# A change to a kernel

A Trainium2 kernel in raw Bass. Each change is traced through the code before it is run; then its result is given, and at the end why.

## The inputs

From the reference program:

~~~python
D_MODEL = 1024
BATCH = 1
SEQ = 256
DEPTH = 2
N_DENSE = (DEPTH + 1) // 2
N_MOE = DEPTH // 2
MLA_HEADS = 8
MLA_NOPE = 64
MLA_ROPE = 32
MLA_QK = MLA_NOPE + MLA_ROPE
MLA_V = 64
MLA_Q_RANK = D_MODEL // 4
MLA_KV_RANK = D_MODEL // 4
ROPE_BASE = 10000.0
Q_BLOCK = 128
GLA_HEADS = 4
GLA_DK = 64
GLA_DV = 128
GLA_GATE_RANK = 16
GLA_TAU = 16.0
GLA_CHUNK = 16
POOL_WINDOWS = (2, 4, 8, 16)
POOL_GROUP = 128
POOL_WIDTH = 4 * POOL_GROUP
N_BRANCH = 3
BRANCH_WIDTH = 512
D_FF = 2816
N_EXPERTS = 8
TOP_K = 2
D_EXPERT = 1408
EPS = 1e-6
IN_SPLITS = (MLA_Q_RANK, MLA_KV_RANK, MLA_ROPE,
             GLA_HEADS * GLA_DK, GLA_HEADS * GLA_DK, GLA_HEADS * GLA_DV, GLA_GATE_RANK, GLA_HEADS * GLA_DV,
             POOL_WIDTH, N_BRANCH * D_MODEL)
D_IN = sum(IN_SPLITS)
kernel_name = 'hybrid_mla_gla_pool_gated_moe'
_drawn_inputs = setup_inputs
def setup_inputs(seed: int = 0) -> dict:
    key = jax.random.key(seed)
    ks = jax.random.split(key, 32)
    f32 = jnp.float32
    def w(k, shape, fan_in):
        return jax.random.normal(k, shape, f32) * fan_in ** -0.5
    def gain(k, shape):
        return 1.0 + 0.05 * jax.random.normal(k, shape, f32)
    x = jax.random.normal(ks[0], (BATCH, SEQ, D_MODEL), f32)
    offset = jax.random.randint(ks[1], (BATCH, 1), 0, 1024, dtype=jnp.int32)
    positions = jnp.arange(SEQ, dtype=jnp.int32)[None, :] + offset
    return {
        'x': x,
        'positions': positions,
        'g_mix': gain(ks[2], (DEPTH, D_MODEL)),
        'w_in': w(ks[3], (DEPTH, D_MODEL, D_IN), D_MODEL),
        'g_cq': gain(ks[4], (DEPTH, MLA_Q_RANK)),
        'w_uq': w(ks[5], (DEPTH, MLA_Q_RANK, MLA_HEADS * MLA_QK), MLA_Q_RANK),
        'g_ckv': gain(ks[6], (DEPTH, MLA_KV_RANK)),
        'w_ukv': w(ks[7], (DEPTH, MLA_KV_RANK, MLA_HEADS * (MLA_NOPE + MLA_V)), MLA_KV_RANK),
        'g_qk_q': gain(ks[8], (DEPTH, MLA_QK)),
        'g_qk_k': gain(ks[9], (DEPTH, MLA_QK)),
        'w_gla_gate_up': w(ks[10], (DEPTH, GLA_GATE_RANK, GLA_HEADS * GLA_DK), GLA_GATE_RANK),
        'b_gla_gate': 0.1 * jax.random.normal(ks[11], (DEPTH, GLA_HEADS * GLA_DK), f32),
        'g_gla_out': gain(ks[12], (DEPTH, GLA_DV)),
        'w_pool': w(ks[13], (DEPTH, len(POOL_WINDOWS), POOL_GROUP, POOL_GROUP), POOL_GROUP),
        'pool_scale': gain(ks[14], (DEPTH, POOL_WIDTH)),
        'w_branch': w(ks[15], (DEPTH, N_BRANCH, BRANCH_WIDTH, D_MODEL), BRANCH_WIDTH),
        'w_out': w(ks[16], (DEPTH, D_MODEL, D_MODEL), D_MODEL),
        'g_ffn': gain(ks[17], (DEPTH, D_MODEL)),
        'w_ffn_gate': w(ks[18], (N_DENSE, D_MODEL, D_FF), D_MODEL),
        'w_ffn_up': w(ks[19], (N_DENSE, D_MODEL, D_FF), D_MODEL),
        'w_ffn_down': w(ks[20], (N_DENSE, D_FF, D_MODEL), D_FF),
        'w_router': w(ks[21], (N_MOE, D_MODEL, N_EXPERTS), D_MODEL),
        'w_exp_gate': w(ks[22], (N_MOE, N_EXPERTS, D_MODEL, D_EXPERT), D_MODEL),
        'w_exp_up': w(ks[23], (N_MOE, N_EXPERTS, D_MODEL, D_EXPERT), D_MODEL),
        'w_exp_down': w(ks[24], (N_MOE, N_EXPERTS, D_EXPERT, D_MODEL), D_EXPERT),
    }
def setup_inputs(seed=0):
    import zlib
    import numpy as np
    out = dict(_drawn_inputs(seed))
    spreads = {}
    factors = {'g_cq': 3.548, 'g_ckv': 2.795, 'g_qk_q': 4.46, 'g_qk_k': 4.525}
    for name, (base, spread) in spreads.items():
        noise = np.random.default_rng([zlib.crc32(name.encode()), seed]).standard_normal(out[name].shape)
        drawn = base * np.exp(spread * noise) if base else spread * noise
        out[name] = __import__('jax').numpy.asarray(drawn.astype(out[name].dtype))
    for name, factor in factors.items():
        out[name] = (out[name] * factor).astype(out[name].dtype)
    return out
~~~

## The kernel

This version passes the check below. Parts that the changes do not touch are left out, as marked.

~~~python
import concourse.bass as bass
from concourse import mybir
from contextlib import ExitStack
import numpy as np
D, T, DEPTH, P = 1024, 256, 2, 128
KD = D // P
TT = T // P
H, NOPE, ROPE, DV = 8, 64, 32, 64
QK = NOPE + ROPE
HALF = ROPE // 2
RANK = D // 4
KR = RANK // P
# ... lines 13 to 19 left out
DFF, NE, DE = 2816, 8, 1408
# ... lines 21 to 35 left out
UNIT_LOADS = ["G0", "U0", "G1", "U1", "D0", "G2", "U2", "D1", "G3", "U3", "D2", "D3"]
NDENSE = DFF // UF
CAP = 96
# ... lines 39 to 44 stand in the diff
                17: [("tr", 2)], 19: [("gu", 3)], 20: [("tr", 3)]}
BATCHES = [(0, 2), (2, 3), (5, 3)]
BATCH_IN = {1: 1, 3: 2}
# ... lines 48 to 80 left out
    bank, n = AUX[key]
# ... lines 82 to 130 left out
    for L, name in USES:
# ... lines 132 to 138 left out
def hybrid_trunk(nc, A, out):
    F32, F32R, I32, U32, BF16 = (mybir.dt.float32, mybir.dt.float32r, mybir.dt.int32, mybir.dt.uint32,
                                 mybir.dt.bfloat16)
    ALU, ACT, AX = mybir.AluOpType, mybir.ActivationFunctionType, mybir.AxisListType
    ADD, SUB, MUL, MAX, MIN = ALU.add, ALU.subtract, ALU.mult, ALU.max, ALU.min
    ctx = ExitStack()
    with ctx:
        def sb(name, shape, dt=F32):
            return ctx.enter_context(nc.sbuf_tensor(name, shape, dt))
        def over(*wanted):
            with ExitStack() as tmp:
                return [tmp.enter_context(nc.sbuf_tensor(name, shape, dt)) for name, shape, dt in wanted]
        sems = {}
        def sem(name):
            if name not in sems:
                sems[name] = ctx.enter_context(nc.semaphore(name))
            return sems[name]
        ring = sb("ring", [P, NSLOT, SLOT])
        x_tok = sb("x_tok", [P, TT, D])
        hT, = over(("hT", [P, KD, T], F32))
# ... lines 159 to 196 left out
        _, yA_hi, yA_lo = over(("scr_low", [P, 2048], F32), ("yA_hi", [P, KB, T], F32R), ("yA_lo", [P, KB, T], F32R))
# ... lines 198 to 203 left out
        mg_hi, mg_lo = over(("mg_hi", [P, KD, T], F32R), ("mg_lo", [P, KD, T], F32R))
        _, yB_hi, yB_lo = over(("qk_low", [P, 2048], F32), ("yB_hi", [P, KB, T], F32R), ("yB_lo", [P, KB, T], F32R))
        y_parts = {0: (yA_hi, yA_lo), 2: (yB_hi, yB_lo), 1: (yA_hi, yA_lo)}
        psel, _, selT = over(("psel", [P, TT, NE, CAP], F32R), ("qk_mid", [P, 512], F32), ("selT", [P, NE, T], F32R))
# ... lines 208 to 211 left out
        y_tok = qk[:, 4 * T:8 * T].rearrange("p (a h c) -> p a h c", a=TT, h=GH)
        sg = ys[:, KB:2 * KB, :].rearrange("p k t -> p (k t)").rearrange("p (a c) -> p a c", a=TT)
        rqs = sb("rqs", [P, TT * H])
# ... lines 215 to 220 stand in the diff
        ones = sb("ones", [P, P])
        zb = sb("zb", [P, P], BF16)
        maskc = sb("maskc", [P, 3 * P])
        lower = sb("lower", [P, LEVELS - 2, T], mybir.dt.uint8)
        winf = sb("winf", [P, NG, PADW])
        grope = sb("grope", [P, 2, DEPTH, ROPE])
# ... lines 227 to 233 left out
        sloti = scr[:, PADW:PADW + CAP].bitcast(I32)
# ... lines 235 to 242 left out
        def inv_rms(w, a=None):
            return rns[:, 2 * w:2 * w + 2] if a is None else rns[:, 2 * w + a:2 * w + a + 1]
        def half_inv(L, a):
            x = 4 * DEPTH + 2 * L + a
            return rns[:, x:x + 1]
        def by_row(ap, n):
            return ap.unsqueeze(2).broadcast_to([P, TT, n])
        def every(ap, n):
            return ap.unsqueeze(1).broadcast_to([ap.shape[0], n, T])
# ... lines 252 to 257 left out
        hidf = big[:, 5120:5120 + 3 * T].rearrange("p (f t) -> p f t", f=3)
        sile = big[0:CAP, 4608:4608 + 2 * GB].rearrange("p (f t) -> p f t", f=2)
        hide = big[0:CAP, 5376:5376 + 2 * GB].rearrange("p (f t) -> p f t", f=2)
# ... lines 261 to 270 stand in the diff
        posf = scr[:, 5 * T + TT:5 * T + 2 * TT]
        wr = sb("wr", [P, KD, NE])
        rsm = sb("rsm", [P, 16])
        npi = sb("npi", [P, 1], I32)
        PS = ctx.enter_context(nc.psum_tensor("PS", [P, 8, 512], F32))
# ... lines 276 to 279 left out
        def use(L, name):
            b, n = USE[(L, name)]
            return PS[:, b, :], sem(f"bank_full{b}"), sem(f"bank_free{b}"), n
# ... lines 283 to 287 left out
        def expert_unit(n):
            return 1, n
# ... lines 290 to 318 left out
        def round_hi(act, u, j, kind, n):
            b, uses = half_buffer(u, j)
            i = j // 2
            act.wait_ge(sem(f"slot_full{i % NSLOT}"), 16 * (PER * n + filled(2 * kind + 1, i % NSLOT) + i // NSLOT + 1))
            if not isinstance(uses, int) or uses > 1:
                act.wait_ge(sem(f"split_used{b}"), uses - 1)
            words, w0 = half_words(j)
            act.activation(split_parts(u, j)[0], ring[:, i % NSLOT, w0:w0 + words], ACT.Copy)\
               .then_inc(sem(f"hi_ready{b}"), 1)
        def rest_lo(dve, u, j):
            b, _ = half_buffer(u, j)
            wait_hi(dve, u, j)
            words, w0 = half_words(j)
            hi, lo = split_parts(u, j)
            dve.tensor_tensor(lo, ring[:, (j // 2) % NSLOT, w0:w0 + words], hi.bitcast(F32), SUB).then_inc(sem(f"lo_ready{b}"), 1)
# ... lines 334 to 362 left out
        def _(sp):
# ... lines 364 to 452 left out
            def store(passes):
                for i in range(4):
                    a, c = divmod(i, 2)
                    b, n = aux_use(0, "scatter", NE, i)
                    sp.wait_ge(sem(f"aux_free{b}"), n + 1 if isinstance(passes, int) else AUX_USES[b] * passes)
# ... lines 458 to 469 left out
        def _(pe):
# ... lines 471 to 481 left out
            def evacuated(L, name):
                _, _, free, n = use(L, name)
                pe.wait_ge(free, n + 1)
# ... lines 485 to 496 left out
            def spread(w):
# ... lines 498 to 500 left out
                pe.matmul(PS[:, 6, 0:T], ones[:, :], rdiag, start=True, stop=True).then_inc(sem("rnb_full"), 1)
# ... lines 502 to 529 left out
            def token_after_token(L, name, dsts, fulls, x_hi=h_hi, x_lo=h_lo, k0=0, total=KD, between={}, source=None):
                cols = W_IN[name][1] if name in W_IN else 512
                per = PIECE_WORDS[name] // cols
                for a in range(TT):
                    for p in range(PIECES):
# ... lines 535 to 540 left out
                        for k in range(per):
                            kt = k0 + p * per + k
                            if source and kt % 4 == 0:
                                evacuated(L, f"{source}{a}{kt // 4}")
                            t = slice(a * P, (a + 1) * P)
                            for y, (xx, ww) in enumerate(((x_hi, hi), (x_lo, hi), (x_hi, lo))):
                                mm = pe.matmul(dsts[a], xx[:, kt, t], ww[:, k, :],
                                               start=(kt == 0 and y == 0 and (a == 0 or fulls[0] is not None)),
                                               stop=(kt == total - 1 and y == 2), skip_group_check=True)
# ... lines 550 to 553 left out
            def pair(L, name):
                bank, full = begin(L, name)
                by_pieces(L, name, [(full, [(bank[:, j * T:(j + 1) * T], j * P, P, None) for j in range(2)])])
# ... lines 557 to 562 stand in the diff
                bank, full = begin(-1, "par")
                pe.transpose(bank[:, 0:NPAR], ring[0:NPAR, NSLOT - 1, 0:P], ident[0:NPAR, 0:NPAR]).then_inc(full, 1)
            def mixer(L):
# ... lines 566 to 628 left out
                def gate(i):
# ... lines 630 to 632 left out
                    for a in range(TT):
                        if i % 2 == 0 and gate_no(L, i):
                            pe.wait_ge(sem(f"gate_free{a}"), gate_no(L, i))
                        groups.append((sem(f"gate_full{a}"), [(PS[:, 6 + a, :], 0, 512, a)]))
# ... lines 637 to 796 left out
            def dense(u, first=False):
# ... lines 798 to 854 left out
                if not first:
                    for a in range(TT):
                        for j in range(HALVES - NSPLIT, HALVES):
                            if a == 1 and j == HALVES - 1:
# ... lines 859 to 867 left out
                dense(i)
            mixer(1)
# ... lines 870 to 893 stand in the diff
            def gather(r, batch, k, wide):
                e0, ne = BATCHES[batch]
                for part, rows in enumerate((htok_hi, htok_lo)):
                    b, n = aux_use(r, "gather", batch, k, part)
                    wait_aux_free(pe, b, n)
                    pe.wait_ge(sem(("htok_hi_ready", "htok_lo_ready")[part]), 2 * TT if k + wide > KD // 2 else TT)
                    for i in range(wide):
                        for a in range(TT):
                            mm = pe.matmul(PS[:, 4 + b, i * ne * CAP:(i + 1) * ne * CAP], rows[:, a, (k + i) * P:(k + i + 1) * P],
                                           psel[:, a, e0:e0 + ne, :], start=(a == 0), stop=(a == TT - 1))
                    mm.then_inc(sem(f"aux_full{b}"), 1)
            def scatter(r, e, n, part):
                pe.wait_ge(sem("ye_lo_ready"), 2 * n + 2)
                for c in (2 * part, 2 * part + 1):
# ... lines 908 to 910 left out
                    rows, w = selT[0:CAP, e, a * P:(a + 1) * P], slice(d * 512, (d + 1) * 512)
                    pe.matmul(PS[:, 4 + b, :], rows, ye_hi[0:CAP, w], start=True, stop=False)
                    pe.matmul(PS[:, 4 + b, :], rows, ye_lo[0:CAP, w], start=False, stop=True).then_inc(sem(f"aux_full{b}"), 1)
            def turn(r, e, n, g):
# ... lines 915 to 918 left out
                for i in range(gn):
                    mm = pe.transpose(PS[:, 4 + b, i * CAP:(i + 1) * CAP], hide[:, g % 2, i * P:(i + 1) * P],
                                      ident[0:CAP, 0:CAP])
# ... lines 922 to 931 stand in the diff
                for c in (2 * part, 2 * part + 1):
                    b, uses = aux_use(r, "scatter", 0, c)
                    wait_aux_free(pe, b, uses)
                    for i in range(2):
                        for a in range(TT):
                            mm = pe.transpose(PS[0:CAP, 4 + b, i * T + a * P:i * T + (a + 1) * P],
                                              psel[:, a, 2 * c + i, :].bitcast(F32), ident[:, :])
                    mm.then_inc(sem(f"aux_full{b}"), 1)
            def expert(r, e, n):
# ... lines 941 to 952 left out
                for j in range(HALVES):
# ... lines 954 to 959 left out
                    if name[0] == "D":
# ... lines 961 to 963 left out
                        if name == "D0" and j % 2 == 0 and not (isinstance(n, int) and n == 0):
                            pe.wait_ge(sem("ye_lo_ready"), 2 * n)
                        for x in range(gn):
                            t, c = divmod((j % 2) * gn + x, 2)
                            t += g0
                            w = slice(x * 512, (x + 1) * 512)
                            mm = three(PS[0:CAP, 6 + c, :], hdT_hi[:, t, :], hdT_lo[:, t, :], hi[:, w], lo[:, w],
                                       t == 0, t == FT - 1)
                    else:
                        up = name[0] == "U"
                        if j % 2 == 0 and not up and (g >= 2 or not (isinstance(n, int) and n == 0)):
                            pe.wait_ge(sem("hide_ready"), len(GROUPS) * n + g - 1)
                        for k in range(KD // 2):
                            kt = (j % 2) * KD // 2 + k
# ... lines 978 to 984 stand in the diff
                            turn(r, e, n, x)
                        elif what == "scatter" and e == 0:
                            prepare(r, x)
                        elif what == "scatter":
                            scatter(r, e - 1, n - 1, x)
                        elif what == "gather":
# ... lines 991 to 996 stand in the diff
                for e in range(NE):
                    expert(r, e, n + e)
                for part in range(2):
                    scatter(r, NE - 1, n + NE - 1, part)
# ... lines 1001 to 1009 left out
        def _(pool):
# ... lines 1011 to 1040 left out
            pool.iota(sloti[:, :], pattern=[[1, CAP]], base=0, channel_multiplier=0).then_inc(sem("iotas"), 1)
            for L in range(DEPTH):
# ... lines 1043 to 1067 left out
                for g, w in enumerate(WINDOWS):
# ... lines 1069 to 1071 left out
                    pool.tensor_tensor(u[:, g, PADW:W], win[:, PADW:W], u[:, g, PADW:W], SUB).then_inc(sem("pooled"), 1)
# ... lines 1073 to 1083 left out
        def _(act):
            rows = ring[:, NSLOT - 1, 0:P]
            act.dma_start(gain, A["g_mix"][0:1, :].broadcast_to([P, D])).then_inc(sem("gain_in"), 16)
# ... lines 1087 to 1093 left out
            act.dma_start(wr[:, :, :], A["w_router"][0].rearrange("(k p) e -> p k e", p=P)).then_inc(sem("router_in"), 16)
# ... lines 1095 to 1105 left out
            def split(L, name, pieces=range(PIECES)):
                s, r = slot_of(L, name)
                act.wait_ge(sem(f"slot_full{s}"), 16 * r)
                for p in pieces:
                    piece_done(act, L, name, p)
                    raw, hi, _ = piece_of(L, name, p)
                    act.activation(hi, raw, ACT.Copy).then_inc(sem("m_hi_ready"), 1)
            FIRST, LAST = range(PIECES - 1), [PIECES - 1]
            def load_gain(w):
                act.dma_start(gain, A[("g_mix", "g_ffn")[w % 2]][w // 2:w // 2 + 1, :].broadcast_to([P, D])).then_inc(sem("gain_in"), 16)
# ... lines 1116 to 1121 left out
            def roots(w):
                act.wait_ge(sem("squared"), 2 * w + 2)
                act.activation(inv_rms(w), ssn[:, :], ACT.Sqrt, bias=eps[:, 0:1], scale=1.0 / D).then_inc(sem("rn_ready"), 1)
            def high(w, a, c):
                bank, free = full(w // 2, f"{('hm', 'hf')[w % 2]}{a}{c}")
                x = bank.rearrange("p (k t) -> p k t", t=P)
                k = slice(4 * c, 4 * c + 4)
                if w == 2 * DEPTH - 1:
                    act.activation(hT[:, k, a * P:(a + 1) * P], x, ACT.Copy).then_inc(free, 1)
                else:
                    act.activation(h_hi[:, k, a * P:(a + 1) * P], x, ACT.Copy).then_inc(sem("h_hi_ready"), 1)
            def token_high(a, c):
                d = slice(c * 512, (c + 1) * 512)
                act.wait_ge(sem("xn_ready"), norm_block(2 * DEPTH - 1, a, c) + 1)
                act.activation(htok_hi[:, a, d], xn[:, a, d], ACT.Copy).then_inc(sem("htok_hi_ready"), 1)
            def spread(w):
                act.wait_ge(sem("rnb_full"), w + 1)
                act.activation(rnb[:, :], PS[:, 6, 0:T], ACT.Copy).then_inc(sem("rnb_set"), 1)
            def mixer(L):
# ... lines 1141 to 1147 left out
                if L == 0:
                    bank, free = full(-1, "par")
                    act.activation(par[:, :], bank[:, 0:NPAR], ACT.Copy).then_inc(free, 1)
                    freed(-1, "par")
                    c = PCOL["g_qk_q"]
                    act.activation(par[NOPE:QK, c:c + 2 * DEPTH], ones[NOPE:QK, 0:2 * DEPTH], ACT.Copy).then_inc(sem("gains_ready"), 1)
# ... lines 1154 to 1159 left out
                act.wait_ge(sem("rn_set"), w + 1)
# ... lines 1161 to 1172 left out
                for a in range(TT):
# ... lines 1174 to 1176 left out
                    act.activation(krt[:, 0, a, :], bank[:, RANK:RANK + ROPE], ACT.Copy, scale=inv_rms(w, a)).then_inc(sem("kr_in"), 1)
                act.wait_ge(sem("latent_inverse"), L + 1)
                for a in range(TT):
                    bank, free = full(L, f"ckv{a}")
                    act.activation(latn[:, a, RANK:2 * RANK], bank[:, 0:RANK], ACT.Copy, scale=rl[:, 2 + a:3 + a]).then_inc(free, 1)
# ... lines 1182 to 1227 left out
                for x in QUADS:
                    a, hf = int(x[0]), int(x[1])
                    bank, free = full(L, f"tq{x}")
                    act.activation(q[:, 4 * hf:4 * hf + 4, a * P:(a + 1) * P], bank[0:QK, :].rearrange("p (h t) -> p h t", h=4),
                                   ACT.Copy, scale=pcol("g_qk_q", L, QK)).then_inc(free, 1)
# ... lines 1233 to 1289 left out
                def turned(h):
# ... lines 1291 to 1294 left out
                    act.activation(PT[:, h % 2, :], bank[:, 0:3 * P], ACT.Copy).then_inc(free, 1)
                def values(i):
                    bank, free = full(L, f"o{i}")
                    act.activation(ys[:, i, :], bank[:, 0:T], ACT.Copy).then_inc(free, 1)
# ... lines 1299 to 1332 left out
                high(w + 1, 0, 0), high(w + 1, 1, 0)
                split(L, "out3", LAST)
                if L == DEPTH - 1:
# ... lines 1336 to 1346 stand in the diff
                    load_gain(w + 2)
                    squared(w + 1, 0), squared(w + 1, 1), roots(w + 1)
                else:
                    squared(w + 1, 0)
            def dense(u, first=False):
                def gate_up(g):
# ... lines 1353 to 1357 left out
                    act.activation(hid_hi[:, g0:g0 + gn, :], hidf[:, 0:gn, :], ACT.Copy).then_inc(sem("hid_hi_ready"), 1)
                for j in range(HALVES):
                    for _, g in DENSE_AFTER.get(j - NSPLIT, ()):
                        gate_up(g)
                    if not (first and j < NSPLIT):
# ... lines 1363 to 1370 left out
            def tokens(r, batch, k, wide):
# ... lines 1372 to 1375 left out
                act.activation(hTe[:, s0:s0 + ne, 0, k:k + wide, :],
                               PS[:, 4 + b, 0:wide * ne * CAP].rearrange("p (k e c) -> p e k c", k=wide, e=ne), ACT.Copy)\
                   .then_inc(sem(f"aux_free{b}"), 1)
            def rows_out(n):
                wait_used(act, expert_unit(n), HALVES - 1)
                for c in range(2):
                    act.activation(ye_hi[0:CAP, c * 512:(c + 1) * 512], PS[0:CAP, 6 + c, :], ACT.Copy).then_inc(sem("ye_hi_ready"), 1)
            def expert(r, e, n):
                for j in range(HALVES + 1):
                    if j == ESPLIT - 1 and e > 0:
                        rows_out(n - 1)
                    for what, g in expert_after(e, j - ESPLIT):
# ... lines 1388 to 1395 stand in the diff
                                    act.activation(rsm[:, 2:4], rsm[:, 0:2], ACT.Exp).then_inc(sem("top_exp"), 1)
                            wait_used(act, expert_unit(n), HALF_OF[f"U{g}"] + 1)
                            if g >= 2 or not (isinstance(n, int) and n == 0):
                                act.wait_ge(sem("hide_ready"), len(GROUPS) * n + g - 1)
                            act.activation(sile[:, g % 2, 0:gn * P], PS[0:CAP, 2 * (g % 2), 0:gn * P], ACT.Silu,
                                           scale=rsl[0:CAP, e:e + 1])\
                               .then_inc(sem("sile_ready"), 1)
                        elif what == "tr":
# ... lines 1404 to 1406 left out
                            act.activation(hdT_hi[:, g0:g0 + gn, :], PS[:, 4 + b, 0:gn * CAP].rearrange("p (k c) -> p k c", k=gn),
                                           ACT.Copy).then_inc(sem("hdT_hi_ready"), 1)
                        elif what == "gather":
                            tokens(r, BATCH_IN[e], g, 1)
                        elif what == "scatter" and e == 0:
                            for c in (2 * g, 2 * g + 1):
                                b, uses = aux_use(r, "scatter", 0, c)
# ... lines 1414 to 1427 stand in the diff
            one_pass(0)
            act.wait_ge(sem("passes_known"), 1)
# ... lines 1430 to 1434 left out
        def _(dve):
# ... lines 1436 to 1478 left out
            def rope_factors():
                dve.wait_ge(sem("rope_tables"), 1)
                dve.wait_ge(sem("grope_in"), 16 * 2 * DEPTH)
# ... lines 1482 to 1515 left out
            def low(w, a, c):
# ... lines 1517 to 1519 left out
                dve.tensor_tensor(h_lo[y], bank.rearrange("p (k t) -> p k t", t=P), h_hi[y].bitcast(F32), SUB).then_inc(free, 1)
            def token_low(a, c):
                d = slice(c * 512, (c + 1) * 512)
                dve.wait_ge(sem("htok_hi_ready"), norm_block(0, 0, 0) + a + 2 * c + 1)
                dve.tensor_tensor(htok_lo[:, a, d], xn[:, a, d], htok_hi[:, a, d].bitcast(F32), SUB).then_inc(sem("htok_lo_ready"), 1)
            def inverse(w):
# ... lines 1526 to 1531 left out
                ins.then_inc(sem("rn_set"), 1)
                dve.wait_ge(sem("rn_set"), w + 1)
# ... lines 1534 to 1539 left out
            def split(L, name, pieces=range(PIECES)):
                for p in pieces:
                    dve.wait_ge(sem("m_hi_ready"), piece_no(L, name, p) + 1)
                    raw, hi, lo = piece_of(L, name, p)
                    dve.tensor_tensor(lo, raw, hi.bitcast(F32), SUB).then_inc(sem("m_lo_ready"), 1)
            FIRST, LAST = range(PIECES - 1), [PIECES - 1]
            def mixer(L):
# ... lines 1547 to 1549 left out
                def v_half(name, c):
                    bank, free = full(L, name)
                    dve.tensor_tensor(gvt[:, :, c * 256:(c + 1) * 256], two(bank), by_row(inv_rms(w), 256), MUL).then_inc(free, 1)
                def x_dense(a, c):
                    x = x_tok[:, a, c * 512:(c + 1) * 512]
                    dve.scalar_tensor_tensor(x, PS[:, 4 + 2 * a + c, :], inv_rms(w - 1, a), x, MUL, ADD).then_inc(sem("x_dense"), 1)
# ... lines 1556 to 1561 left out
                if L:
                    wait_used(dve, dense_unit(NDENSE - 1), HALVES - 1)
# ... lines 1564 to 1594 left out
                def out_gate(i):
# ... lines 1596 to 1598 left out
                    dve.scalar_tensor_tensor(y, th[:, :, :], 1.0, two(bank), ADD, MUL).then_inc(free, 1)
# ... lines 1600 to 1619 left out
                dve.tensor_tensor(rk16.rearrange("p (a h) -> p a h", a=TT), rk16.rearrange("p (a h) -> p a h", a=TT),
                                  sskr.unsqueeze(2).broadcast_to([P, TT, H]), ADD).then_inc(sem("k_sums"), 1)
# ... lines 1622 to 1648 left out
                def longer(v):
# ... lines 1650 to 1652 left out
                    dve.tensor_tensor(x[:, :, 1, :], x[:, :, 1, :], ends, ADD).then_inc(sem("cum_ready"), 1)
# ... lines 1654 to 1682 left out
                def masked(h):
# ... lines 1684 to 1687 left out
                    for a, w in ((0, slice(0, P)), (1, slice(P, 3 * P))):
                        dve.tensor_tensor_reduce(Pr[:, h % 3, w], bank[:, w], maskc[:, w], rqs[:, a * H + h:a * H + h + 1], -NEG,
                                                 ADD, MIN, nbs[:, h % 2, a:a + 1]).then_inc(free if a else sem("nb_ready"), 1)
# ... lines 1691 to 1775 left out
                def yt_low(a):
# ... lines 1777 to 1779 left out
                    dve.scalar_tensor_tensor(lo, bank.rearrange("p (h t) -> p h t", t=P), pcol("g_gla_out", L),
                                             hi.bitcast(F32), MUL, SUB).then_inc(free, 1)
                    freed(L, f"yt{a}")
                    dve.engine_nop().then_inc(sem("y_lo_ready"), 1)
                def merge(n, m):
# ... lines 1785 to 1788 left out
                    if n == 0:
                        dve.scalar_tensor_tensor(dst, g, 1.0, bank, ADD, MUL).then_inc(free, 1)
                        return
                    dve.scalar_tensor_tensor(g, g, 1.0, bank, ADD, MUL).then_inc(free, 1)
# ... lines 1793 to 1798 left out
                def merged_low(m):
# ... lines 1800 to 1803 left out
                    dve.tensor_tensor(mg_lo[y], bank.rearrange("p (k t) -> p k t", t=P), mg_hi[y].bitcast(F32), SUB).then_inc(free, 1)
# ... lines 1805 to 1816 left out
                def x_plus(c, a):
                    bank, free = full(L, f"w{c}{a}")
                    x = x_tok[:, a, c * 512:(c + 1) * 512]
                    dve.scalar_tensor_tensor(x, bank, 0.5, x, MUL, ADD).then_inc(free, 1)
# ... lines 1821 to 1834 left out
                if L < DEPTH - 1:
                    low(w + 1, 0, 0), low(w + 1, 1, 0)
                    split(L, "out3", LAST)
# ... lines 1838 to 1845 stand in the diff
                    rest_lo(dve, (L, 0), 1)
                    low(w + 1, 1, 1)
# ... lines 1848 to 1854 stand in the diff
                    if first and g == 0:
                        dve.wait_ge(sem("rnb_set"), 2)
                    def gate_scaled(t):
# ... lines 1858 to 1861 left out
                        dve.tensor_tensor(sil[:, t, :], PS[:, tile_bank(g0 + t), 0:T], rnb[:, :], MUL).then_inc(sem("gate_scaled"), 1)
                    def hidden(t):
                        dve.wait_ge(sem("sil_ready"), FT * u + g0 + t + 1)
                        dve.tensor_tensor(hidf[:, t, :], sil[:, t, :], PS[:, tile_bank(g0 + t), T:2 * T], MUL)\
# ... lines 1866 to 1873 left out
                    dve.tensor_tensor(hid_lo[:, g0:g0 + gn, :], hidf[:, 0:gn, :], hid_hi[:, g0:g0 + gn, :].bitcast(F32), SUB)\
                       .then_inc(sem("hid_lo_ready"), 1)
                for j in range(HALVES):
                    for _, g in DENSE_AFTER.get(j - NSPLIT, ()):
                        gate_up(g)
                    if not (first and j < NSPLIT):
                        rest_lo(dve, dense_unit(u), j)
            mixer(0)
            dense(0, first=True)
            with dve.Fori(1, NDENSE) as i:
                dense(i)
# ... lines 1885 to 1891 stand in the diff
                step(dve.tensor_tensor(m12[:, a, :, :], iot8[:, :].unsqueeze(1).broadcast_to([P, 2, NE]),
                                       rf8[:, a, 0:2].unsqueeze(2).broadcast_to([P, 2, NE]), ALU.is_equal))
                dve.tensor_tensor(msel[:, a, :], m12[:, a, 0, :], m12[:, a, 1, :], ADD).then_inc(sem("msel_ready"), 1)
                dve.wait_ge(sem("msel_ready"), a + 1)
            def selected(a, e0, ne):
                dve.tensor_tensor(psel[:, a, e0:e0 + ne], slots[:, :].unsqueeze(1).broadcast_to([P, ne, CAP]),
                                  pos[:, a, e0:e0 + ne].unsqueeze(2).broadcast_to([P, ne, CAP]), ALU.is_equal)\
                   .then_inc(sem("psel_ready"), 1)
            def tokens(r, batch, k, wide):
# ... lines 1901 to 1904 left out
                dve.tensor_copy(hTe[:, s0:s0 + ne, 1, k:k + wide, :],
                                PS[:, 4 + b, 0:wide * ne * CAP].rearrange("p (k e c) -> p e k c", k=wide, e=ne))\
                   .then_inc(sem(f"aux_free{b}"), 1)
            def rows_out(n):
                for c in range(2):
                    w = slice(c * 512, (c + 1) * 512)
                    dve.wait_ge(sem("ye_hi_ready"), 2 * n + c + 1)
                    dve.tensor_tensor(ye_lo[0:CAP, w], PS[0:CAP, 6 + c, :], ye_hi[0:CAP, w].bitcast(F32), SUB)\
                       .then_inc(sem("ye_lo_ready"), 1)
            def added(r, e, part):
                for c in (2 * part, 2 * part + 1):
# ... lines 1916 to 1919 left out
                    dve.scalar_tensor_tensor(x, PS[:, 4 + b, :], wt[:, a, e - 1:e], x, MUL, ADD).then_inc(sem(f"aux_free{b}"), 1)
            def expert(r, e, n):
                for j in range(HALVES + 1):
                    if j == ESPLIT - 1 and e > 0:
                        rows_out(n - 1)
# ... lines 1925 to 1930 stand in the diff
                        elif what == "tr":
                            g0, gn = GROUPS[g]
                            b, _ = aux_use(r, "tr", e, g)
                            dve.wait_ge(sem("hdT_hi_ready"), len(GROUPS) * n + g + 1)
                            dve.tensor_tensor(hdT_lo[:, g0:g0 + gn, :],
                                              PS[:, 4 + b, 0:gn * CAP].rearrange("p (k c) -> p k c", k=gn),
                                              hdT_hi[:, g0:g0 + gn, :].bitcast(F32), SUB).then_inc(sem(f"aux_free{b}"), 1)
                        elif what == "scatter" and e > 0:
# ... lines 1939 to 1945 stand in the diff
                step(dve.tensor_reduce(rsm[:, 8:9], PS[:, RANK_BANKS[2], 0:NE], AX.X, MAX))
# ... lines 1947 to 1952 stand in the diff
                step(dve.reciprocal(rsm[:, 4:6], rsm[:, 4:6]))
                step(dve.tensor_tensor(rsm[:, 6:8], rsm[:, 2:4], rsm[:, 4:6], MUL))
                pairs = rsm[:, 4:8].rearrange("p (j a) -> p j a", j=2)
                step(dve.tensor_tensor(pairs, pairs, inv_rms(2 * DEPTH - 1).unsqueeze(1).broadcast_to([P, 2, TT]), MUL))
                for a in range(TT):
                    step(dve.tensor_scalar(wt[:, a, :], m12[:, a, 1, :], rsm[:, 6 + a:7 + a], None, MUL))
                    step(dve.scalar_tensor_tensor(wt[:, a, :], m12[:, a, 0, :], rsm[:, 4 + a:5 + a], wt[:, a, :], MUL, ADD))
                step(dve.tensor_scalar(rsm[:, 9:10], rsm[:, 8:9], float(CAP), 1.0, ALU.is_gt, ADD))
                for r in range(2, PASSES):
                    step(dve.scalar_tensor_tensor(rsm[:, 9:10], rsm[:, 8:9], float(r * CAP), rsm[:, 9:10], ALU.is_gt, ADD))
                dve.tensor_copy(npi[:, :], rsm[:, 9:10]).then_inc(sem("passes_known"), 1)
            def one_pass(r):
                n = r * NE
                e0, ne = BATCHES[0]
                if not isinstance(r, int):
                    dve.wait_ge(sem("stored"), 64)
                for a in range(TT):
                    if isinstance(r, int):
                        dve.wait_ge(sem("rank_full"), a + 1)
                        step(dve.scalar_tensor_tensor(pos[:, a, :], PS[:, RANK_BANKS[a], 0:NE], BIG, msel[:, a, :], ADD, MUL))
                    selected(a, e0, ne)
                if isinstance(r, int):
                    token_low(1, 1)
# ... lines 1976 to 1982 stand in the diff
                dve.wait_ge(sem("psel_ready"), 4 * r + 4)
                dve.tensor_scalar(pos[:, :, :], pos[:, :, :], float(CAP), None, SUB).then_inc(sem("pos_step"), 1)
                dve.wait_ge(sem("pos_step"), r + 1)
                if isinstance(r, int):
                    most_rows()
                for e in range(NE):
                    if e == 1 and isinstance(r, int):
                        weigh()
                    expert(r, e, n + e)
                rows_out(n + NE - 1)
                for part in range(2):
                    added(r, NE, part)
# ... lines 1995 to 2002 left out
        self.eng, self.sem, self.n = eng, sem, 0
# ... lines 2004 to 2027 left out
~~~

## The check

Each version is built for the chip and then run in the instruction-level simulator with its race detector on. The run must end, and the outputs must be finite and agree with the reference within bounds. A version can fail by a data race, a semaphore race, a deadlock, NaN or inf, wrong values, a read of memory that it has not written, or a refusal by the build. The simulator fills memory that was never written with NaN and refuses most reads of bytes that still belong to an earlier tile.

## Change 1, to the kernel above

~~~diff
--- before.py
+++ after.py
@@ -39,6 +39,7 @@
 PASSES = -(-T // CAP)
 HALVES = 2 * len(UNIT_LOADS)
 NSPLIT, ESPLIT = 3, 4
+EARLY = 4
 HALF_OF = {f"{c}{g}": 2 * UNIT_LOADS.index(f"{c}{g}") for c in "GUD" for g in range(len(GROUPS))}
 DENSE_AFTER = {HALF_OF[f"U{g}"] + 1: [("gu", g)] for g in range(4)}
 EXPERT_AFTER = {3: [("gu", 0), ("scatter", 0)], 4: [("scatter", 1)], 6: [("tr", 0)], 7: [("gu", 1)], 11: [("tr", 1)], 13: [("gu", 2)],
@@ -215,6 +216,7 @@
         rns = sb("rns", [P, 2 * 2 * DEPTH + 2 * DEPTH])
         rnb = sb("rnb", [P, T])
         rsl = sb("rsl", [P, NE])
+        rsp = sb("rsp", [P, TT, 2], F32R)
         small = sb("small", [P, 64])
         qkd = sb("qkd", [P, 2, 2 * T])
         ident = sb("ident", [P, P])
@@ -261,10 +263,12 @@
         slots = sb("slots", [P, CAP])
         us = u[:, :, :].rearrange("p g t -> p (g t)")
         tri = us[:, 0:P]
-        lg, rt8, rf8, msel, wt, pos = (us[:, P + i * TT * NE:P + (i + 1) * TT * NE].rearrange("p (a e) -> p a e", a=TT)
+        _, rt8, rf8, msel, wt, pos = (us[:, P + i * TT * NE:P + (i + 1) * TT * NE].rearrange("p (a e) -> p a e", a=TT)
                                        for i in range(6))
         ri8 = us[:, 2 * P:2 * P + TT * NE].bitcast(U32).rearrange("p (a e) -> p a e", a=TT)
         m12 = us[:, 2 * P + 32:2 * P + 64].rearrange("p (a j e) -> p a j e", a=TT, j=2)
+        lgT = us[0:NE, 2 * P + 256:2 * P + 256 + T]
+        logit_of = (7, slice(0, NE)), (6, slice(T, T + NE))
         iot8 = sb("iot8", [P, NE])
         wgu = rows3[0:GRANK, 0:DEPTH, :]
         posi = scr[:, 5 * T:5 * T + TT].bitcast(I32)
@@ -557,6 +561,10 @@
             def by_tokens(L, name):
                 bank, full = begin(L, name)
                 return (full, [(bank[:, a * 256:(a + 1) * 256], 0, 256, a) for a in range(TT)])
+            def zeros(n, b):
+                for _ in range(n):
+                    pe.matmul(PS[:, b, :], zb[:, :], zb[:, :].unsqueeze(1).broadcast_to([P, 4, P]), start=True, stop=True,
+                              skip_group_check=True)
             pe.wait_ge(sem("ident_ready"), 1)
             def parameters():
                 pe.wait_ge(sem("params_in"), 16 * len(PARAMS))
@@ -870,24 +878,34 @@
             for a in range(TT):
                 pe.wait_ge(sem(f"gate_free{a}"), gate_no(2, 0))
             pe.wait_ge(sem("router_ready"), 1)
-            def logits(a, c):
-                evacuated(1, f"hf{a}{c}")
+            def logits(c, tokens):
+                for a in tokens:
+                    evacuated(1, f"hf{a}{c}")
+                t = slice(tokens[0] * P, (tokens[-1] + 1) * P)
                 for i in range(4 * c, 4 * c + 4):
-                    mm = pe.matmul(PS[:, 6 + a, 0:NE], hT[:, i, a * P:(a + 1) * P], wr[:, i, :],
-                                   start=(i == 0), stop=(i == KD - 1))
+                    mm = pe.matmul(PS[0:NE, 6, t], wr[:, i, :], hT[:, i, t], start=(i == 0), stop=(i == KD - 1),
+                                   skip_group_check=True)
                 return mm
-            logits(0, 0), logits(1, 0)
+            def turn_logits(a):
+                pe.wait_ge(sem("logits_copied"), 1)
+                b, w = logit_of[a]
+                pe.transpose(PS[:, b, w], lgT[:, a * P:(a + 1) * P], ident[0:NE, 0:NE]).then_inc(sem("logits_full"), 1)
+            logits(0, [0, 1])
             turn_h(1, "hf", 1, 1)
-            logits(0, 1).then_inc(sem("logits_full"), 1)
-            logits(1, 1).then_inc(sem("logits_full"), 1)
+            logits(1, [0, 1]).then_inc(sem("logits_made"), 1)
             for b in range(NB):
                 mixer_left(1, b)
+            turn_logits(0)
+            zeros(1, 0)
+            turn_logits(1)
+            zeros(3, 0)
             first_rank, second_rank, totals = (PS[:, b, 0:NE] for b in RANK_BANKS)
             pe.wait_ge(sem("tri_ready"), 1)
             pe.wait_ge(sem("msel_ready"), 1)
             pe.matmul(first_rank, tri, msel[:, 0, :], start=True, stop=True).then_inc(sem("rank_full"), 1)
             pe.matmul(second_rank, ones[:, :], msel[:, 0, :], start=True, stop=False)
             pe.matmul(totals, ones[:, :], msel[:, 0, :], start=True, stop=False)
+            zeros(2, 0)
             pe.wait_ge(sem("msel_ready"), 2)
             pe.matmul(second_rank, tri, msel[:, 1, :], start=False, stop=True).then_inc(sem("rank_full"), 1)
             pe.matmul(totals, ones[:, :], msel[:, 1, :], start=False, stop=True).then_inc(sem("totals_full"), 1)
@@ -922,10 +940,10 @@
                 mm.then_inc(sem(f"aux_full{b}"), 1)
             def row_scales(r):
                 pe.wait_ge(sem("psel_ready"), 4 * r + 4)
-                pe.wait_ge(sem("rn_set"), 2 * DEPTH)
+                pe.wait_ge(sem("rsp_ready"), 2)
                 for e in range(NE):
                     for a in range(TT):
-                        mm = pe.matmul(PS[0:CAP, 6, e:e + 1], psel[:, a, e, :].bitcast(F32), inv_rms(2 * DEPTH - 1, a),
+                        mm = pe.matmul(PS[0:CAP, 6, 2 * e:2 * e + 2], psel[:, a, e, :], rsp[:, a, :],
                                        start=(e == 0 and a == 0), stop=(a == TT - 1), skip_group_check=True)
                 mm.then_inc(sem("rsl_full"), 1)
             def prepare(r, part):
@@ -978,7 +996,7 @@
                             mm = three(PS[0:CAP, 2 * (g % 2) + up, 0:gn * P], hTe_hi[:, kt, :], hTe_lo[:, kt, :],
                                        hi[:, k, :], lo[:, k, :], kt == 0, kt == KD - 1)
                     used(mm, expert_unit(n), j)
-                    if e == 0 and j == 2:
+                    if e == 0 and j == 3:
                         row_scales(r)
                     for what, x in expert_after(e, j):
                         if what == "tr":
@@ -991,6 +1009,8 @@
                             gather(r, BATCH_IN[e], x, 1)
             def one_pass(r):
                 n = r * NE
+                if isinstance(r, int):
+                    zeros(3, 0)
                 pe.wait_ge(sem("psel_ready"), 4 * r + 2)
                 for k in range(0, KD, 2):
                     gather(r, 0, k, 2)
@@ -1336,11 +1356,13 @@
                     token_high(0, 0), token_high(1, 0)
                 for j in range(2):
                     round_hi(act, (L, 0), j, L, 0)
-                high(w + 1, 0, 1)
                 if L == DEPTH - 1:
                     token_high(0, 1)
+                high(w + 1, 0, 1)
                 high(w + 1, 1, 1)
                 if L == DEPTH - 1:
+                    act.wait_ge(sem("logits_made"), 1)
+                    act.activation(lgT[:, :], PS[0:NE, 6, 0:T], ACT.Copy).then_inc(sem("logits_copied"), 1)
                     token_high(1, 1)
                 round_hi(act, (L, 0), 2, L, 0)
                 if L < DEPTH - 1:
@@ -1388,8 +1410,6 @@
                         if what == "gu":
                             g0, gn = GROUPS[g]
                             if e == 0 and g == 0:
-                                act.wait_ge(sem("rsl_full"), r + 1)
-                                act.activation(rsl[0:CAP, :], PS[0:CAP, 6, 0:NE], ACT.Copy).then_inc(sem("rsl_ready"), 1)
                                 act.wait_ge(sem("rsl_ready"), r + 1)
                                 if isinstance(r, int):
                                     act.wait_ge(sem("logit_gap"), 1)
@@ -1414,14 +1434,18 @@
                                 wait_aux_full(act, b, uses)
                                 act.activation(selT[0:CAP, 2 * c:2 * c + 2, :], two(PS[0:CAP, 4 + b, :]), ACT.Copy)\
                                    .then_inc(sem(f"aux_free{b}"), 1)
-                    if j < HALVES and not (j < NSPLIT and isinstance(n, int) and n == 0):
+                    if j < HALVES and not (j < EARLY and isinstance(n, int) and n == 0):
                         round_hi(act, expert_unit(n), j, 1, n)
             def one_pass(r):
                 n = r * NE
                 for k in range(0, KD, 2):
                     tokens(r, 0, k, 2)
                 if isinstance(r, int):
+                    for j in range(NSPLIT, EARLY):
+                        round_hi(act, expert_unit(0), j, 1, 0)
                     squared(2 * DEPTH - 1, 1), roots(2 * DEPTH - 1)
+                    act.wait_ge(sem("rn_set"), 2 * DEPTH)
+                    act.activation(rsp[:, :, 0], inv_rms(2 * DEPTH - 1), ACT.Copy).then_inc(sem("rsp_ready"), 1)
                 for e in range(NE):
                     expert(r, e, n + e)
                 rows_out(n + NE - 1)
@@ -1838,8 +1862,11 @@
                 else:
                     split(L, "out3", LAST)
                     token_low(0, 0), token_low(1, 0)
-                rest_lo(dve, (L, 0), 0)
+                if L < DEPTH - 1:
+                    rest_lo(dve, (L, 0), 0)
                 x_plus(1, 0), gained(w + 1, 0, 1)
+                if L == DEPTH - 1:
+                    token_low(0, 1)
                 x_plus(1, 1), gained(w + 1, 1, 1)
                 if L < DEPTH - 1:
                     low(w + 1, 0, 1)
@@ -1848,7 +1875,7 @@
                     rest_lo(dve, (L, 0), 2)
                     inverse(w + 1), diagonal(w + 1)
                 else:
-                    token_low(0, 1)
+                    rest_lo(dve, (L, 0), 0)
             def dense(u, first=False):
                 def gate_up(g):
                     g0, gn = GROUPS[g]
@@ -1885,7 +1912,7 @@
             mixer(1)
             for a in range(TT):
                 dve.wait_ge(sem("logits_full"), a + 1)
-                lg = PS[:, 6 + a, 0:NE]
+                lg = PS[:, logit_of[a][0], logit_of[a][1]]
                 step(dve.max(rt8[:, a, :], lg))
                 step(dve.max_index(ri8[:, a, :], rt8[:, a, :], lg))
                 step(dve.tensor_copy(rf8[:, a, 0:2], ri8[:, a, 0:2]))
@@ -1925,6 +1952,10 @@
                     for what, g in expert_after(e, j - ESPLIT):
                         if what == "gu":
                             g0, gn = GROUPS[g]
+                            if e == 0 and g == 0:
+                                dve.wait_ge(sem("rsl_full"), r + 1)
+                                dve.tensor_reduce(rsl[0:CAP, :], PS[0:CAP, 6, 0:2 * NE].rearrange("p (e s) -> p e s", s=2), AX.X, ADD)\
+                                   .then_inc(sem("rsl_ready"), 1)
                             dve.wait_ge(sem("sile_ready"), len(GROUPS) * n + g + 1)
                             dve.tensor_tensor(hide[:, g % 2, 0:gn * P], sile[:, g % 2, 0:gn * P],
                                               PS[0:CAP, 2 * (g % 2) + 1, 0:gn * P], MUL).then_inc(sem("hide_ready"), 1)
@@ -1939,7 +1970,7 @@
                             added(r, e, g)
                         elif what == "gather":
                             tokens(r, BATCH_IN[e], g, 1)
-                    if j < HALVES and not (j < NSPLIT and isinstance(n, int) and n == 0):
+                    if j < HALVES and not (j < EARLY and isinstance(n, int) and n == 0):
                         rest_lo(dve, expert_unit(n), j)
             def most_rows():
                 dve.wait_ge(sem("totals_full"), 1)
@@ -1947,6 +1978,8 @@
                 step(dve.tensor_tensor(rsm[:, 0:2], rt8[:, :, 1], rt8[:, :, 0], SUB))
                 inverse(2 * DEPTH - 1)
                 dve.tensor_tensor(rsm[:, 0:2], rsm[:, 0:2], inv_rms(2 * DEPTH - 1), MUL).then_inc(sem("logit_gap"), 1)
+                dve.wait_ge(sem("rsp_ready"), 1)
+                dve.tensor_tensor(rsp[:, :, 1], inv_rms(2 * DEPTH - 1), rsp[:, :, 0].bitcast(F32), SUB).then_inc(sem("rsp_ready"), 1)
             def weigh():
                 dve.wait_ge(sem("top_exp"), 1)
                 step(dve.tensor_scalar(rsm[:, 4:6], rsm[:, 2:4], 1.0, None, ADD))
@@ -1976,7 +2009,7 @@
                 for k in range(0, KD, 2):
                     tokens(r, 0, k, 2)
                 if isinstance(r, int):
-                    for j in range(1, NSPLIT):
+                    for j in range(1, EARLY):
                         rest_lo(dve, (1, 0), j)
                 for a in range(TT):
                     selected(a, e0 + ne, NE - ne)
~~~

### Trace

1. Hunks in order.
   - `EARLY = 4` is added.
   - `rsp` [P,2,2] F32R is added, 16 bytes a partition.
   - The `lg` view is dropped. `lgT` = `us[0:8, 512:768]`, and `logit_of` = bank 7 cols 0:8 and bank 6 cols 256:264.
   - PE `zeros` writes all of bank 0.
   - PE logits become [8,256] in bank 6, are copied to `lgT`, then turned. Semaphores: `logits_made`, `logits_copied`.
   - PE `row_scales` takes `psel` as F32R against `rsp`, into 16 columns of bank 6, after half 3. It waits `rsp_ready` 2.
   - ACT: `token_high(0,1)` moves up, the `lgT` copy is added, `rsl` leaves ACT, half 3 is rounded early, and `rsp` hi is written.
   - DVE: `token_low(0,1)` moves up, `rest_lo` 0 moves down, and the `rsl` reduce and `rsp` lo are added.

2. Does `lgT` hit a neighbour? `tri` covers 0:128. The six views sit at 128+16i and end at 224. `ri8` covers 256:272 and `m12` 288:320. `lgT` starts at 2*128+256 = 512 and ends at 768, so these are disjoint. `u` is [P, 4, PADW+T] by its slices, so at least 1024 words, and 768 is in bounds. Its earlier tenant is the layer 1 pool branch. PE reads of it precede `logits(1, [0, 1]).then_inc(sem("logits_made"), 1)`, and matmuls complete in program order, as the Trainium skill's TensorE page states. ACT writes `lgT` only after `act.wait_ge(sem("logits_made"), 1)`. Other aliases of those columns would be in omitted lines.

3. Logit shapes. `wr[:, i, :]` is a [128,8] stationary operand and `hT[:, i, 0:256]` a [128,256] moving one, so the output is [8,256]: one KiB of bank 6. i=0 starts, i=7 stops, and the turn of `hf11` falls between with the bank's bits intact unless it uses bank 6. The old code held open groups in banks 6 and 7 across the same turn, so `hf11` is in neither. Both token halves are awaited through `for a in tokens: evacuated(...)`.

4. Turning. `lgT[:, a*128:(a+1)*128]` is [8,128] and the identity [8,8], giving [128,8], F32 throughout. Both turns wait `logits_copied` 1, so ACT has left bank 6 before PE writes cols 256:264. DVE reads token 0 in bank 7 while PE may write bank 6: different banks. Token 1 is read only after `logits_full` 2, which PE raises at the second turn.

5. Could the rank matmuls meet DVE reading token 1 in bank 6? They start at `msel_ready` 1. That is safe if `RANK_BANKS` excludes 6; its value is in the omitted lines. Likewise bank 0 must not be a rank bank, because `zeros(2, 0)` follows the first rank with no wait. The printed lines give some bounds. Totals are read in `most_rows()`, after the first gathers, while PE may already be writing gate half 0 to bank 0; so totals cannot be in bank 0. For the two ranks and bank 6 the printed lines do not settle it.

6. Who may still read bank 0 at the first `zeros`? It follows `mixer_left(1, b)` for every bank, whose body is hidden. Independently, the logits need the final `x_tok`, which needs every `x_plus`, so the `w` banks have been read; the `hf` banks are awaited by `evacuated`. Later zeros in pass 0 precede the first expert matmul on the same PE queue. `zb` broadcast to [P,4,P] is 512 columns, exactly one bank, and bf16 operands agree.

7. Deadlock around the reordered tails? ACT: `token_high` (0,0), (1,0), halves 0 and 1, `token_high(0,1)`, `high(0,1)`, `high(1,1)`, wait `logits_made`, copy, `token_high(1,1)`, half 2. DVE: `token_low` (0,0), (1,0), `x_plus(1,0)`, `gained(0,1)`, `token_low(0,1)`, `x_plus(1,1)`, `gained(1,1)`, `rest_lo` 0. `token_low(0,1)` waits `htok_hi_ready` 0+0+2+1 = 3, and ACT's third such increment needs only `gained(0,1)`, which is earlier on DVE. `logits_made` needs both `high` calls, earlier on ACT, and `x_plus(1,1)`, which does not wait for the copy. `token_low(1,1)` in the pass waits 4, met after the copy. The chain has no cycle.

8. The moved `token_low(0,1)` no longer follows `x_plus(1,1)`. Could `htok_lo` words 512:1024 alias something PE still reads for `w11`? `token_low(1,0)` already wrote words 1024:1536 earlier than that point, on both sides of the change, so a whole-tensor tenant would already be gone. The placement itself is omitted.

9. Half 3 in pass 0. ACT rounds halves 0,1,2 in the mixer and 3 in `range(NSPLIT, EARLY)`; the expert loop skips j<4 only for n=0 and begins at 4. DVE does 0 in the mixer, then `range(1, EARLY)` = 1,2,3. Each is done once. If half 3 shares half 0's buffer, ACT waits for PE half 0, which needs DVE's tokens and `rest_lo` 0, both earlier on DVE. ACT's own tokens precede it also. This closes.

10. `rsp`. ACT waits `rn_set` 4, given by DVE's `inverse(3)`, which needs ACT's `roots`, earlier on ACT. ACT writes column 0 and `rsp_ready` goes to 1. DVE waits 1, writes column 1 and raises it to 2. PE waits 2. The first wait can be met only by ACT, since DVE's increment comes after that wait. DVE reaches this in `most_rows` before experts; PE reaches `row_scales` after half 3, for which lo 3 is already issued.

11. `row_scales` operands: both F32R, [128,96] by [128,2], output cols 2e:2e+2, the last 14:16. The start at e=0,a=0 clears bank 6 bits in the written quadrants; later columns overwrite first and then add, as the Trainium skill's PSUM page describes for disjoint columns. Selection is 0/1, so hi and lo sums add back to the scale. `tensor_reduce` reads [96,8,2] and writes [96,8] in F32, one PSUM input, legal on VectorE.

12. `rsl` waits. DVE waits `rsl_full` r+1 and raises `rsl_ready`; ACT waits r+1 before Silu. DVE then waits `sile_ready`, so no cycle. For the next pass, DVE has awaited every earlier `sile_ready`, so overwriting `rsl` is ordered after ACT's reads. Bank 6 is rewritten by D0 at half 8. PE's turn of group 0 after half 6 needs DVE's hidden product, which follows the reduce through ACT's wait on `rsl_ready`.

13. On pass r>0, `row_scales` rewrites bank 6 after the previous pass's `scatter(r-1, NE-1, ...)`, which waited for `ye_lo_ready` and hence both readers. `rsp` is never rewritten, so value 2 stays true.

14. No printed line yields a fault. The riskiest access is `zeros` on bank 0 beside the ranks and old readers; the mixer readers are closed by the `evacuated` calls and `mixer_left`, while the rank-bank choice stays unseen. The forecast is a pass, with a bank conflict as the leading alternative.

Verdict before the run: it passes the check (chance of passing: 75 in 100).

### Result

The version passed the check. It also gave the right result on a Trainium2 chip.

## Why change 1 passed

A near version failed with a data race:

~~~text
PsumBankConflict: PSUM bank conflict (core 0): Activation READ(PS) and the earlier PE WRITE(PS) both use PSUM bank 6, partitions 0-31, and nothing orders them: the earlier instruction is PE instruction #3912 and engine Activation is only synchronized with PE instructions through #3908.
Prior Instruction I-5267 :  PE Matmult out=[dt.float32@PS_set+3200:[[4096, 8], [1, 128]]] in=[dt.float32@hT_set+1920:[[2048, 128], [1, 128]], dt.float32@wr_set+56:[[64, 128], [1, 8]]] start_tensor_calc=False stop_tensor_calc=True tile_size=(128, 32) tile_position=(0, 0)  update:S[logits_made]++1
[cut]
~~~

From that version to this one:

~~~diff
--- before.py
+++ after.py
@@ -888,11 +888,10 @@
                 return mm
             def turn_logits(a):
-                pe.wait_ge(sem("logits_copied"), a + 1)
+                pe.wait_ge(sem("logits_copied"), 1)
                 b, w = logit_of[a]
                 pe.transpose(PS[:, b, w], lgT[:, a * P:(a + 1) * P], ident[0:NE, 0:NE]).then_inc(sem("logits_full"), 1)
             logits(0, [0, 1])
             turn_h(1, "hf", 1, 1)
-            logits(1, [0]).then_inc(sem("logits_made"), 1)
-            logits(1, [1]).then_inc(sem("logits_made"), 1)
+            logits(1, [0, 1]).then_inc(sem("logits_made"), 1)
             for b in range(NB):
                 mixer_left(1, b)
@@ -1363,10 +1362,7 @@
                 high(w + 1, 1, 1)
                 if L == DEPTH - 1:
-                    for a in range(TT):
-                        act.wait_ge(sem("logits_made"), a + 1)
-                        act.activation(lgT[:, a * P:(a + 1) * P], PS[0:NE, 6, a * P:(a + 1) * P], ACT.Copy)\
-                           .then_inc(sem("logits_copied"), 1)
-                        if a == 0:
-                            token_high(1, 1)
+                    act.wait_ge(sem("logits_made"), 1)
+                    act.activation(lgT[:, :], PS[0:NE, 6, 0:T], ACT.Copy).then_inc(sem("logits_copied"), 1)
+                    token_high(1, 1)
                 round_hi(act, (L, 0), 2, L, 0)
                 if L < DEPTH - 1:
@@ -1439,5 +1435,5 @@
                                 act.activation(selT[0:CAP, 2 * c:2 * c + 2, :], two(PS[0:CAP, 4 + b, :]), ACT.Copy)\
                                    .then_inc(sem(f"aux_free{b}"), 1)
-                    if j < HALVES and not (j < NSPLIT and isinstance(n, int) and n == 0):
+                    if j < HALVES and not (j < EARLY and isinstance(n, int) and n == 0):
                         round_hi(act, expert_unit(n), j, 1, n)
             def one_pass(r):
@@ -1446,4 +1442,6 @@
                     tokens(r, 0, k, 2)
                 if isinstance(r, int):
+                    for j in range(NSPLIT, EARLY):
+                        round_hi(act, expert_unit(0), j, 1, 0)
                     squared(2 * DEPTH - 1, 1), roots(2 * DEPTH - 1)
                     act.wait_ge(sem("rn_set"), 2 * DEPTH)
~~~

The easiest place to break was ACT's new copy of the logits out of PSUM bank 6. PE accumulates `PS[0:NE, 6, t]` there for both token halves, and ACT reads `PS[0:NE, 6, 0:T]`.

The near version split the second half into `logits(1, [0])` and `logits(1, [1])`, each raising `logits_made`. ACT waited only for `a + 1`. After value 1 it read columns 0:128 while the four matmuls for token half 1 could still be writing.

The message names that pair. PE instruction #3912 writes PS+3200, which is 6*512+128, and ACT is ordered only through #3908, four instructions earlier. Disjoint columns do not help: the Trainium skill's PSUM page makes the hazard bank × 32-partition quadrant, and the message's bank 6, partitions 0-31 agrees.

Here `logits(1, [0, 1]).then_inc(sem("logits_made"), 1)` hangs the only increment on the i=7 matmul that covers all 256 tokens. The TensorE page says matmuls complete in program order, so `act.wait_ge(sem("logits_made"), 1)` orders ACT after every logit write. In the other direction, `pe.wait_ge(sem("logits_copied"), 1)` keeps the second turn's write to bank 6, columns 256:264, behind one whole copy.

This version passed the simulator and, separately, the chip. The near version on a chip: not run.

The trace in hindsight. The pass was reached mostly for sound reasons. Step 2 quoted the deciding increment and wait but used them for `lgT`; step 4 closed only the reverse direction in bank 6. Step 14 called `zeros` on bank 0 riskiest, while the near run broke on bank 6.

Step 7 is false in "needs only `gained(0,1)`": ACT first issues `round_hi` for halves 0 and 1, each with a `slot_full` wait. No deadlock followed. Its count of 3 also takes the unprinted `norm_block(0, 0, 0)` as 0.

Steps 5, 6, 8 and 12 rest partly on left-out lines: `RANK_BANKS`, `mixer_left`, the placement of `htok_lo`, and the waits in `turn`. The pass shows no conflict from any of these in this version.

To carry over. When several matmul groups are merged into one PSUM bank and another engine copies it out, check that the awaited increment covers the last matmul into that bank and quadrant that is not held behind the copy, not merely the last one into the columns being read.
